# A change to a kernel

A Trainium2 kernel in raw Bass. Each change is traced through the code before it is run; then its result is given, and at the end why.

## The inputs

From the reference program:

~~~python
D_MODEL = 1024
BATCH = 1
SEQ = 2048
DEPTH = 1
DEC_BATCH = 1
DEC_SEQ = 32
PAST_LEN = 512
CHUNK = 64
MIX_WIDTH = D_MODEL
POOL_WIDTH = MIX_WIDTH // 2
POOL_WINDOWS = (2, 4, 8, 16)
POOL_GROUPS = len(POOL_WINDOWS)
POOL_GROUP_WIDTH = POOL_WIDTH // POOL_GROUPS
POOL_HIST = max(POOL_WINDOWS) - 1
SB_WIDTH = MIX_WIDTH - POOL_WIDTH
SB_HEAD_DIM = 64
SB_HEADS = SB_WIDTH // SB_HEAD_DIM
SB_SCALE = 1.0 / math.sqrt(SB_HEAD_DIM)
QBLOCK = 128
D_FF = int(math.ceil(8 * D_MODEL / 3 / 256)) * 256
DEEPNORM_ALPHA = (2 * DEPTH) ** 0.25
DEEPNORM_BETA = (8 * DEPTH) ** -0.25
LN_EPS = 1e-5
kernel_name = "pool_stickbreak_hybrid_stream_step"
_drawn_inputs = setup_inputs
def setup_inputs(seed: int = 0) -> dict:
    key = jax.random.key(seed)
    kk = jax.random.split(key, 20)
    f32 = jnp.float32
    nrm = lambda k, shape: jax.random.normal(k, shape, f32)
    v_col = jnp.concatenate([jnp.ones((POOL_WIDTH + 2 * SB_WIDTH,), f32),
                             jnp.full((SB_WIDTH,), DEEPNORM_BETA, f32)])
    return {
        "x_prompt": nrm(kk[0], (BATCH, SEQ, D_MODEL)),
        "x_sample": nrm(kk[1], (DEC_BATCH, DEC_SEQ, D_MODEL)),
        "cache_k": nrm(kk[2], (DEPTH, DEC_BATCH, PAST_LEN, SB_HEADS, SB_HEAD_DIM)),
        "cache_v": DEEPNORM_BETA * nrm(kk[3], (DEPTH, DEC_BATCH, PAST_LEN, SB_HEADS, SB_HEAD_DIM)),
        "state_pool": nrm(kk[4], (DEPTH, DEC_BATCH, POOL_HIST, POOL_WIDTH)),
        "c_prompt": nrm(kk[5], (BATCH, D_MODEL)),
        "c_sample": nrm(kk[6], (DEC_BATCH, D_MODEL)),
        "w_ada": 0.5 * D_MODEL ** -0.5 * nrm(kk[7], (DEPTH, D_MODEL, 6 * D_MODEL)),
        "b_ada": 0.02 * nrm(kk[8], (DEPTH, 6 * D_MODEL)),
        "w_in": D_MODEL ** -0.5 * nrm(kk[9], (DEPTH, D_MODEL, POOL_WIDTH + 3 * SB_WIDTH)) * v_col,
        "w_pool": POOL_GROUP_WIDTH ** -0.5 * nrm(kk[10], (DEPTH, POOL_GROUPS, POOL_GROUP_WIDTH, POOL_GROUP_WIDTH)),
        "pool_scale": 1.0 + 0.1 * nrm(kk[11], (DEPTH, POOL_WIDTH)),
        "w_o": DEEPNORM_BETA * MIX_WIDTH ** -0.5 * nrm(kk[12], (DEPTH, MIX_WIDTH, D_MODEL)),
        "ln1_g": 1.0 + 0.02 * nrm(kk[13], (DEPTH, D_MODEL)),
        "ln1_b": 0.02 * nrm(kk[14], (DEPTH, D_MODEL)),
        "w_gu": D_MODEL ** -0.5 * nrm(kk[15], (DEPTH, D_MODEL, 2 * D_FF)),
        "w_down": DEEPNORM_BETA * D_FF ** -0.5 * nrm(kk[16], (DEPTH, D_FF, D_MODEL)),
        "ln2_g": 1.0 + 0.02 * nrm(kk[17], (DEPTH, D_MODEL)),
        "ln2_b": 0.02 * nrm(kk[18], (DEPTH, D_MODEL)),
    }
def setup_inputs(seed=0):
    import zlib
    import numpy as np
    out = dict(_drawn_inputs(seed))
    spreads = {}
    factors = {'cache_k': 8.0,
     'cache_v': 7.297,
     'state_pool': 4.718,
     'pool_scale': 5.304,
     'ln1_g': 20.531,
     'ln1_b': 21.55,
     'ln2_g': 23.292,
     'ln2_b': 23.719,
     'w_gu': 3.612,
     'w_down': 3.615}
    for name, (base, spread) in spreads.items():
        noise = np.random.default_rng([zlib.crc32(name.encode()), seed]).standard_normal(out[name].shape)
        drawn = base * np.exp(spread * noise) if base else spread * noise
        out[name] = __import__('jax').numpy.asarray(drawn.astype(out[name].dtype))
    for name, factor in factors.items():
        out[name] = (out[name] * factor).astype(out[name].dtype)
    return out
~~~

## The kernel

This version passes the check below. Parts that the changes do not touch are left out, as marked.

~~~python
import concourse.bass as bass
from concourse import mybir
from contextlib import ExitStack
f32 = mybir.dt.float32
f16 = mybir.dt.float16
bf16 = mybir.dt.bfloat16
i32 = mybir.dt.int32
ALU = mybir.AluOpType
ACT = mybir.ActivationFunctionType
AX = mybir.AxisListType
RMAX = bass.bass_isa.ReduceOp.max
P = 128
D = 1024
KD = D // P
SEQ = 2048
NT = SEQ // P
# ... lines 17 to 26 left out
NF = FF // P
# ... lines 28 to 35 left out
def encoder_step(nc, x_prompt, x_sample, cache_k, cache_v, state_pool, c_prompt, c_sample,
# ... lines 37 to 41 left out
    with ctx:
        def sb(name, shape, dt):
            return ctx.enter_context(nc.sbuf_tensor(name, shape, dt))
        def sem(name):
            return ctx.enter_context(nc.semaphore(name))
# ... lines 47 to 52 left out
        gs_dram = nc.dram_tensor("gs_dram", (NF, P, 7, 2, 512), f16).ap()
# ... lines 54 to 68 left out
        def w32(at, n):
            assert at + n <= WORK, (at, n)
            return work[:, at:at + n]
# ... lines 72 to 75 left out
        C_SGU, C_SWD, C_SWO, C_SMIX = 5, 6, 7, 8
# ... lines 77 to 89 left out
        def c1(i, n=1):
            return col[:, i:i + n]
# ... lines 92 to 145 left out
        D_R = [w32(8192, 1024), w32(9216, 1024)]
        D_X1 = [w32(10240, 1024), w32(11264, 1024)]
        D_XH = [w32(12288, 1024), w32(13312, 1024)]
        D_HF = [w32(14352, 1024), w32(15376, 1024)]
        D_STAT = [w32(22544, 16), w32(22560, 16)]
        E_HID = w16(0, NF * 2 * 768).rearrange("p (j h t) -> p j h t", j=NF, h=2)
        E_X1 = [w32(16896 + 1024 * i, 1024) for i in range(3)]
# ... lines 153 to 161 stand in the diff
        E_SIG2 = w32(32944, 384)
        E_SUM = [w32(22576 + 384 * i, 384) for i in range(3)]
        E_DHL = [w16(at, 2048).rearrange("p (h n) -> p h n", h=2)
                 for at in (24624, 25648, 26672, 27696, 22576, 23600)]
        E_DRAW = [w32(28720 + 1024 * i, 1024) for i in range(3)] + [w32(22576, 1024), w32(23600, 1024)]
        E_TMP = w32(31792, 1024)
        E_SIG, E_T = w32(31792, 384), w32(32176, 384)
# ... lines 169 to 207 left out
            sem("ck_mm"), sem("ck_set"), sem("sz_mm"), sem("ssig"), sem("sprod"), sem("sat_mm"),
            sem("sat_set"), sem("so_mm"), sem("so_split"))
        gate_mm, gate_set = sem("gate_mm"), sem("gate_set")
        wo_raw = sem("wo_raw")
        wo_hi, wo_lo = sem("wo_hi"), sem("wo_lo")
        dx_in = [sem("dx_in0"), sem("dx_in1")]
        d_mm, d_mo, d_res, d_aggr1, d_rstd1 = sem("d_mm"), sem("d_mo"), sem("d_res"), sem("d_aggr1"), sem("d_rstd1")
# ... lines 215 to 221 stand in the diff
        t_sum, tok_sum, c_set, add_set = sem("t_sum"), sem("tok_sum"), sem("c_set"), sem("add_set")
        gs_stored, gs_in = sem("gs_stored"), [sem("gs_in0"), sem("gs_in1")]
        e_x1, y_stored = [sem(f"e_x1_{i}") for i in range(3)], [sem(f"y_stored{i}") for i in range(3)]
        e_mo, e_res, e_aggr, e_rstd, e_y = sem("e_mo"), sem("e_res"), sem("e_aggr"), sem("e_rstd"), sem("e_y")
        class Steps:
            def __init__(self, eng, sem_):
                self.eng, self.sem, self.n, self.reg, self.lo, self.per = eng, sem_, 0, None, 0, 0
# ... lines 229 to 243 left out
        def tile_cols(t):
            return slice(t * P, t * P + P) if t < NT else slice(SEQ, TOK)
# ... lines 246 to 268 left out
        def hid_n(grp, j, blk):
            return HID_AT[grp] + len(E_BLKS[grp]) * j + blk + 1
        def blk_width(grp, blk):
            return E_BLKS[grp][blk][1]
        def blk_cols(grp, blk):
            return E_BLKS[grp][blk][0] - E_BLKS[grp][0][0]
        LN2_TILES = [*range(14), NT, *range(14, NT)]
# ... lines 276 to 282 stand in the diff
        GS_MM = {key: at + 1 for at, key in enumerate(GS_STEPS)}
        def product_n(grp, q, j):
            return MM_AT[grp - 1] + GS_MM[q, j]
        def copy_n(grp, c, j):
            return 3 * NF * (grp - 1) + 3 * j + c
        def add_n(grp, a, j):
            return 2 * NF * (grp - 1) + 2 * j + a
# ... lines 290 to 316 left out
        w_gu_c = w_gu[0].rearrange("(k p) (w j n) -> j w p k n", p=P, w=2, n=P)
# ... lines 318 to 332 left out
        def _(sp):
# ... lines 334 to 338 left out
            def load_x(t):
                if t >= 8:
                    sp.wait_ge(a_tr, 8 * (t // 4 - 1))
                if t < NT:
# ... lines 343 to 365 left out
            for t in range(8, NT + 1, 2):
# ... lines 367 to 517 left out
            sp.dma_start(D_LN1[0], ln1_g[0:1, :].partition_broadcast(P)).then_inc(ln_in, 16)
            sp.wait_ge(wo_lo, KD)
            sp.dma_start(D_LN1[1], ln1_b[0:1, :].partition_broadcast(P)).then_inc(ln_in, 16)
            sp.wait_ge(av_mm, NTILE)
            sp.dma_start(D_X[1], xp_t[1]).then_inc(dx_in[1], 16)
            sp.dma_start(C_QS, q_s_dram.rearrange("h p t -> p h t")).then_inc(smp_in, 16)
            sp.dma_start(C_KS, k_s_dram.rearrange("h p t -> p h t")).then_inc(smp_in, 16)
            sp.dma_start(C_VN[0:TS, :], nv_s).then_inc(smp_in, 16)
# ... lines 526 to 535 stand in the diff
                sp.wait_ge(d_x1, t + 1)
                sp.dma_start(x1_t[t], D_X1[s]).then_inc(x1_stored[s], 16)
            for t in range(14):
                step_d(t, t % 2)
# ... lines 540 to 548 stand in the diff
            for t in (14, 15):
                sp.wait_ge(d_x1, t + 1)
                sp.dma_start(x1_t[t], D_X1[t % 2]).then_inc(x1_stored[t % 2], 16)
            sp.wait_ge(d_x1, 17)
# ... lines 553 to 571 stand in the diff
            def x1_in(n):
                tile = LN2_TILES[n]
                if n >= 3:
                    sp.wait_ge(y_stored[n % 3], 16 * (n // 3))
                if tile == NT:
                    sp.dma_start(E_X1[n % 3][0:TS, :], x1_dram[SEQ:TOK, :]).then_inc(e_x1[n % 3], 16)
                else:
                    sp.dma_start(E_X1[n % 3], x1_t[tile]).then_inc(e_x1[n % 3], 16)
            def y_out(n):
                tile = LN2_TILES[n]
                sp.wait_ge(e_y, n + 1)
                if tile == NT:
                    sp.dma_start(y_sample[0], E_X1[n % 3][0:TS, :]).then_inc(y_stored[n % 3], 16)
                else:
                    sp.dma_start(yp_t[tile], E_X1[n % 3]).then_inc(y_stored[n % 3], 16)
            for grp in range(3):
# ... lines 588 to 608 stand in the diff
                    if j in (15, 17, 19) and (15, 17, 19).index(j) < len(second):
# ... lines 610 to 616 stand in the diff
                    load_gs(0, 2, 5)
                    load_gs(0, 5, 7)
                    sp.wait_ge(wd_lo, g0 + 2 * NF)
                    load_gs(1, 0, 2)
                    load_gs(1, 2, 5)
                    load_gs(1, 5, 7)
            for n in (15, 16):
                y_out(n)
            for s in range(3):
                sp.wait_ge(y_stored[s], 16 * ((NT - s) // 3 + 1))
        @block.gpsimd
        def _(pool):
# ... lines 629 to 653 left out
            for t in range(NT + 1):
# ... lines 655 to 679 left out
            def head_split(blk, issued):
# ... lines 681 to 689 left out
                pool.tensor_tensor(dst[1], st, dst[0], ALU.subtract).then_inc(o_split, 1)
# ... lines 691 to 697 left out
                    head_split(blk, min(m + 1, NTILE))
                    blk += 1
            def rstd_d(ready, done, n, s):
                pool.wait_ge(ready, n)
                rstd(D_STAT[s]).then_inc(done, 1)
            def lo_d(t, s, rows=P):
                pool.wait_ge(d_hi, t + 1)
# ... lines 705 to 735 stand in the diff
                cols, n = blk_cols(grp, blk), blk_width(grp, blk)
                pool.wait_ge(hid_hi, hid_n(grp, j, blk))
                pool.tensor_tensor(E_HID[:, j, 1, cols:cols + n], E_H[:, 0:n], E_HID[:, j, 0, cols:cols + n],
                                   ALU.subtract).then_inc(hid_lo, 1)
            def lo_half(grp, j, half):
                cols, n = half_cols(grp, half), half_width(grp)
                full = (E_C2, E_C3)[half][:, 0:n]
                pool.wait_ge(hid_hi, half_n(grp, half, j))
                pool.tensor_tensor(E_HID[:, j, 1, cols:cols + n], full, E_HID[:, j, 0, cols:cols + n],
                                   ALU.subtract).then_inc(hid_lo, 1)
# ... lines 746 to 748 left out
            def token_sums(grp):
# ... lines 750 to 756 left out
                def split(q, k, full):
# ... lines 758 to 761 left out
                    return pool.tensor_tensor(lo, full, hi, ALU.subtract)
                pool.wait_ge(gu_mm, MM_AT[grp - 1])
                pool.wait_ge(wd_lo, 2 * NF * (grp - 1) + 2)
                for k in range(4):
# ... lines 766 to 770 left out
                    pool_step(x, s2, x, ALU.subtract)
                    own.done(split(3, k, x))
                    pool_step(s2, s1, s2, ALU.subtract)
                    own.done(split(2, k, s2))
                    pool_step(s1, part(4 + k, 0, 0), part(4 + k, 0, 1), ALU.add)
                    pool_step(s1, s1, s2, ALU.subtract)
                    own.done(split(4, k, s1))
                    own.wait()
                pool.memset(c1(C_SPARE), 0.0).then_inc(tok_sum, 1)
# ... lines 780 to 790 stand in the diff
                            rstd_e(6 * grp - 3 + j)
                        lo_half(grp, j, 1)
                        lo_half(grp, j, 0)
                if grp < 2:
                    token_sums(grp + 1)
                for n, slot in PASSES[2 * grp]:
                    rstd_e(n)
# ... lines 798 to 800 left out
        def _(act):
            act.wait_ge(ct_mm, 1)
            act.activation(A_CSIG, ps[:, 6, 0:16], ACT.Sigmoid).then_inc(ssig, 1)
            def modulate(src_bank, full, t, s, vec, group, done, rows=P):
                for k in range(KD):
                    ins = act.activation(full[:, k * P:k * P + rows],
                                         ps[:, src_bank + k // 4, (k % 4) * P:(k % 4) * P + rows], ACT.Identity,
# ... lines 808 to 810 left out
            def hi_part(t, full, full_done, hi_done, rows=P):
                act.wait_ge(full_done, t + 1)
                act.activation(hidden_t[:, :, 0, tile_cols(t)], full.rearrange("p (k t) -> p k t", k=KD)[:, :, 0:rows],
                               ACT.Identity).then_inc(hi_done, 1)
            def full_a(g, k):
# ... lines 816 to 819 left out
                act.activation(A_FULL[:, k // 2, k % 2, :], ps[:, 4 + k % 4, :], ACT.Identity,
                               scale=mod_t[:, 1, k, 0:1], bias=mod_t[:, 0, k, 0:1]).then_inc(a_full, 1)
            def high_a(g, q):
                act.wait_ge(a_full, 8 * g + 2 * q + 2)
                act.activation(hidden_t[:, 2 * q:2 * q + 2, 0, BLK * g:BLK * (g + 1)], A_FULL[:, q, :, :],
                               ACT.Identity).then_inc(a_hi, 1)
# ... lines 826 to 832 left out
            def sample_a():
                act.wait_ge(a_tr, 33)
                for k in range(KD):
                    ins = act.activation(A_SFULL[:, k, :], ps[:, 4, TS * k:TS * (k + 1)], ACT.Identity,
# ... lines 837 to 839 left out
                act.activation(hidden_t[:, :, 0, SEQ:TOK], A_SFULL, ACT.Identity).then_inc(a_hi, 1)
            act.wait_ge(mod_set, 1)
            def w_split(c, s):
                act.wait_ge(w_s, c + 1)
                act.activation(B_HL[s][:, 0:KD * P], B_RAW[s], ACT.Identity,
                               scale=c1(C_W + 2 * s)).then_inc(w_hi, 1)
            def evac_pool(c, s):
                for blk in range(5):
                    act.wait_ge(proj_mm, 5 * c + blk + 1)
                    n = PB if blk < 4 else PB - TS
                    if blk == 4:
                        act.activation(B_U[:, 2080:2080 + TS], ps[:, 4, n:PB], ACT.Identity, scale=c1(C_W + 2 * s + 1))
                    act.activation(B_U[:, 16 + PB * blk:16 + PB * blk + n], ps[:, blk, 0:n], ACT.Identity,
                                   scale=c1(C_W + 2 * s + 1)).then_inc(proj_out, 1)
            def evac(c, s, dst, blk):
                act.wait_ge(proj_mm, 5 * c + blk + 1)
                act.activation(dst[:, PB * blk:PB * (blk + 1)], ps[:, blk, 0:PB], ACT.Identity,
                               scale=c1(C_W + 2 * s + 1)).then_inc(proj_out, 1)
            def wpool_evac(g):
                for blk in range(5):
# ... lines 860 to 862 left out
                    act.activation(B_S[g % 2][:, BLK * blk:BLK * blk + n], ps[:, 5 + m % 2, 0:n], ACT.Identity,
# ... lines 864 to 878 left out
            def high_part(c, src):
                act.wait_ge(proj_out, 5 * c + 5)
                act.activation(B_THL[c % 2][:, 0, :], src[:, 0:SEQ], ACT.Identity,
# ... lines 882 to 891 left out
            def rows_out(m):
# ... lines 893 to 896 left out
                act.activation(B_STG[m % 4][0:rows, 0:n], ps[0:rows, 5 + m % 2, 0:n], ACT.Identity).then_inc(kvt_out, 1)
            for c in range(8, 16):
# ... lines 899 to 902 left out
                elif c > 9:
# ... lines 904 to 906 left out
                elif 12 <= c < 14:
                    act.wait_ge(k_stored[s], 64)
                elif c >= 14:
# ... lines 910 to 928 left out
            def plus(m):
# ... lines 930 to 934 left out
                elif u == 2 and j == 0:
# ... lines 936 to 939 left out
                if j == 0 and u in ADA_AT:
# ... lines 941 to 943 left out
                    act.activation(MOD_ROW, ps[:, 0, 256:512], ACT.Identity).then_inc(mod_new, 1)
# ... lines 945 to 950 left out
            def at_copy(k):
# ... lines 952 to 958 left out
                act.activation(C_AT[k % 4][:, j0:BLK], ps[:, 4 + k % 2, j0:BLK], ACT.Identity,
                               scale=c1(C_SMIX)).then_inc(at_act, 1)
            def head_low(blk, k):
# ... lines 962 to 964 left out
                act.activation(C_OLOW[0:HD, :], ps[HD:P, 6 + blk % 2, :], ACT.Identity).then_inc(o_low, 1)
            def pool_high(g, q):
# ... lines 967 to 971 left out
                act.activation(hidden_t[:, g, 0, at], C_POOL[:, at], ACT.Identity, scale=c1(C_SMIX)).then_inc(pool_hi, 1)
            def wo_high(k):
# ... lines 974 to 977 left out
                act.activation(D_WO[k][:, 0, :], D_RAW[k], ACT.Identity, scale=c1(C_SWO)).then_inc(wo_hi, 1)
# ... lines 979 to 1001 left out
                for dst, sc in ((C_SP[g], -SCALE), (C_SA[g], SCALE)):
                    act.activation(dst[:, 0:PAST], ps[:, 6, 0:PAST], ACT.Sigmoid, scale=sc).then_inc(ssig, 1)
                    act.activation(dst[:, PAST:PAST + TS], ps[:, 7, 0:TS], ACT.Sigmoid, scale=sc).then_inc(ssig, 1)
            def tile_d(t, s, first=False, rows=P, group=0):
                act.wait_ge(d_tr, t + 1)
                if not first:
                    act.wait_ge(d_lo, t - 1)
# ... lines 1009 to 1026 stand in the diff
                act.wait_ge(gu_mm, m)
                if m > 1:
                    act.wait_ge(hid_set, m - 1)
                if grp and j == 0 and blk == 0:
                    act.wait_ge(e_res, 6 * grp)
                act.activation(E_SIG[:, 0:n], ps[:, 2 * blk, 0:n], ACT.Sigmoid, scale=c1(C_F1)).then_inc(sig_set, 1)
                act.wait_ge(hid_set, m)
                act.activation(E_HID[:, j, 0, cols:cols + n], E_H[:, 0:n], ACT.Identity).then_inc(hid_hi, 1)
            def copy1(grp, j):
                n = half_width(grp)
                act.wait_ge(gu_mm, product_n(grp, 1, j))
                if j >= 2:
                    act.wait_ge(hid_set, half_n(grp, 0, j - 2))
                elif j == 1:
                    act.wait_ge(e_res, 6 * grp)
                act.activation(E_C1[j % 2][:, 0:n], ps[:, 3 * (j % 2), 0:n], ACT.Identity).then_inc(c_set, 1)
            def copy2(grp, j):
                n = half_width(grp)
                act.wait_ge(gu_mm, product_n(grp, 6, j))
                if j:
                    act.wait_ge(hid_lo, half_n(grp, 0, j - 1))
                act.activation(E_C2[:, 0:n], ps[:, 3 * (j % 2), 0:n], ACT.Identity).then_inc(c_set, 1)
            def copy3(grp, j):
                n = half_width(grp)
                act.wait_ge(gu_mm, product_n(grp, 7, j))
                if j:
                    act.wait_ge(hid_lo, half_n(grp, 1, j - 1))
                act.activation(E_C3[:, 0:n], ps[:, 3 * (j % 2), 0:n], ACT.Identity).then_inc(c_set, 1)
# ... lines 1055 to 1062 left out
            def sigmoid2(grp, j):
                n = half_width(grp)
                act.wait_ge(gu_mm, product_n(grp, 4, j))
                act.wait_ge(add_set, add_n(grp, 2, j))
                act.activation(E_SIG2[:, 0:n], ps[:, 3 * (j % 2), 0:n], ACT.Sigmoid, scale=c1(C_F1)).then_inc(sig_set, 1)
            def high_half(grp, j, half):
                n, cols = half_width(grp), half_cols(grp, half)
                act.wait_ge(hid_set, half_n(grp, half, j))
                act.activation(E_HID[:, j, 0, cols:cols + n], (E_C2, E_C3)[half][:, 0:n],
                               ACT.Identity).then_inc(hid_hi, 1)
            def load_dn(g):
                if g >= 3:
                    act.wait_ge(wd_lo, g - 2)
                j = g % NF
                act.dma_start(draw_home(g), w_down[0, P * j:P * (j + 1), :]).then_inc(wd_raw[g % 3], 16)
            def dn_split(g):
                act.wait_ge(wd_raw[g % 3], 16 * (g // 3 + 1))
                act.activation(E_DHL[slab_home(g)][:, 0, :], draw_home(g), ACT.Identity,
                               scale=c1(C_SWD)).then_inc(wd_hi, 1)
                if 2 <= g % (2 * NF) < 2 * NF - 2:
                    load_dn(g + 2)
            def gate_rows(b):
                act.wait_ge(gate_mm, b + 3)
                act.activation(E_G2[:, b, :], ps[:, 4 + 2 * b:6 + 2 * b, :].rearrange("p a n -> p (a n)"),
                               ACT.Identity).then_inc(gate_set, 1)
            for t in range(15):
                if t == 14:
                    act.wait_ge(so_mm, 2)
                    act.activation(E_TMP, ps[:, 6:8, :].rearrange("p a n -> p (a n)"), ACT.Identity).then_inc(parts_copied, 1)
# ... lines 1092 to 1103 stand in the diff
            def rest_of_slabs(g0):
                load_dn(g0 + 3)
                for g in range(g0 + 2, g0 + 2 * NF):
                    if g0 + 4 <= g < g0 + 2 * NF - 2:
                        act.wait_ge(dn_mm, slab_used(g - 4))
                    elif g == g0 + 2 * NF - 2 and g0 < 4 * NF:
# ... lines 1110 to 1144 stand in the diff
                g0 = 2 * NF * grp
                copy1(grp, 0)
                for j in range(NF):
                    if j:
                        high_half(grp, j - 1, 0)
                    if j == NF - 2:
                        load_dn(g0)
                        load_dn(g0 + 1)
                    sigmoid1(grp, j)
                    copy2(grp, j)
                    if j == NF - 1:
                        act.wait_ge(gu_mm, product_n(grp, 3, NF - 2))
# ... lines 1157 to 1160 left out
                    else:
                        load_dn(g0 + 2)
# ... lines 1163 to 1165 left out
                act.wait_ge(gu_mm, MM_AT[grp])
                rest_of_slabs(g0)
        @block.vector
        def _(v):
# ... lines 1170 to 1190 left out
            def xhat_a(t, rows=P):
                x, stat = A_X[t % 8][0:rows, :], A_STAT[t % 8][0:rows, :]
                v.wait_ge(a_rstd, t + 1)
                v.tensor_scalar(x, x, stat[:, 12:13], stat[:, 15:16], ALU.subtract, ALU.mult).then_inc(a_xhat, 1)
            def low_a(g, q):
                v.wait_ge(a_hi, 4 * g + q + 1)
                hi, lo = [hidden_t[:, 2 * q:2 * q + 2, half, BLK * g:BLK * (g + 1)] for half in range(2)]
                v.tensor_tensor(lo, A_FULL[:, q, :, :], hi, ALU.subtract).then_inc(a_lo, 1)
# ... lines 1199 to 1261 left out
            def prep_scale(c):
# ... lines 1263 to 1269 left out
                if 8 <= c < 12:
                    pair = c - 8
                    step(v.tensor_tensor(small[:, 83:84], c1(C_TF + pair), c1(C_TF + 4 + pair), ALU.mult))
                    for i, sign in enumerate((-SCALE, SCALE)):
                        own.done(v.tensor_scalar(c1(C_Z + 2 * pair + i), small[:, 83:84], sign, None, ALU.mult))
                v.tensor_tensor(c1(C_W + 2 * s + 1), c1(C_W + 2 * s + 1), c1(C_FH), ALU.mult).then_inc(w_s, 1)
            def prep_low(c):
                s = c % 2
                v.wait_ge(w_hi, c + 1)
                v.scalar_tensor_tensor(B_HL[s][:, KD * P:2 * KD * P], B_RAW[s], c1(C_W + 2 * s),
                                       B_HL[s][:, 0:KD * P], ALU.mult, ALU.subtract).then_inc(w_lo, 1)
            def pool_rows(g):
# ... lines 1282 to 1294 left out
                own.done(v.scalar_tensor_tensor(dst[:, first:UW], src[:, first:UW], 1.0 / win,
                                                B_U[:, first:UW], ALU.mult, ALU.subtract))
                step(v.tensor_tensor(dst[:, 16:first], src[:, 16:first], c1(C_INV, win - 1), ALU.mult))
                v.tensor_tensor(dst[:, 16:first], dst[:, 16:first], B_U[:, 16:first],
                                ALU.subtract).then_inc(pooled_set, 1)
# ... lines 1300 to 1306 left out
            def low_part(c, src):
                v.wait_ge(t_hi, c - 3)
                v.scalar_tensor_tensor(B_THL[c % 2][:, 1, :], src[:, 0:SEQ], c1(C_TS + c - 4), B_THL[c % 2][:, 0, :],
                                       ALU.mult, ALU.subtract).then_inc(t_lo, 1)
# ... lines 1311 to 1331 left out
            for g in range(4):
                for q in range(4):
                    t = 4 * g + 8 + q
                    if t <= NT:
                        stats_a(t, P if t < NT else TS)
# ... lines 1337 to 1339 left out
                    if t <= NT and (q == 3 or t == NT):
                        xhat_a(t, P if t < NT else TS)
            v.wait_ge(a_hi, 17)
            v.tensor_tensor(hidden_t[:, :, 1, SEQ:TOK], A_SFULL, hidden_t[:, :, 0, SEQ:TOK],
                            ALU.subtract).then_inc(a_lo, 1)
# ... lines 1345 to 1432 left out
            def pool_low(g, q):
# ... lines 1434 to 1438 left out
                v.scalar_tensor_tensor(hidden_t[:, g, 1, at], C_POOL[:, at], c1(C_SMIX), hidden_t[:, g, 0, at],
                                       ALU.mult, ALU.subtract).then_inc(pool_lo, 1)
            def wo_low(k):
                v.wait_ge(wo_hi, k + 1)
                v.scalar_tensor_tensor(D_WO[k][:, 1, :], D_RAW[k], c1(C_SWO), D_WO[k][:, 0, :],
                                       ALU.mult, ALU.subtract).then_inc(wo_lo, 1)
# ... lines 1445 to 1450 left out
            def fin_scales():
# ... lines 1452 to 1454 left out
                pow2(top[:, 0:3], c1(C_SGU, 3), c1(C_FGU, 3), 3)
# ... lines 1456 to 1506 left out
            def sample_out():
# ... lines 1508 to 1511 left out
                v.tensor_tensor(hidden_t[:, 4:8, 1, SEQ:TOK], st, hidden_t[:, 4:8, 0, SEQ:TOK],
                                ALU.subtract).then_inc(so_split, 1)
# ... lines 1514 to 1520 left out
            def front_d(t):
                s, rows, group = t % 2, P if t < NT else TS, t // NT
                r, bank0 = slice(0, rows), 2 * s if t < NT else 6
                v.wait_ge(d_mm, t + 1)
# ... lines 1525 to 1532 left out
            def xhat_d(t):
                s, r = t % 2, slice(0, P if t < NT else TS)
# ... lines 1535 to 1537 left out
                v.tensor_scalar(D_XH[s][r, :], D_X1[s][r, :], D_STAT[s][r, 12:13], D_STAT[s][r, 15:16],
                                ALU.subtract, ALU.mult).then_inc(d_xhat, 1)
            def back_d(t):
                s, rows = t % 2, P if t < NT else TS
# ... lines 1542 to 1544 left out
                    v.wait_ge(ln_in, 64)
                step(v.scalar_tensor_tensor(D_R[s][r, :], D_R[s][r, :], stat[r, 12:13], D_LN1[0][r, :],
                                            ALU.subtract, ALU.mult))
                if t >= 2:
                    v.wait_ge(x1_stored[s], 16 * (t // 2))
                    v.wait_ge(d_xhat, t - 1)
                v.scalar_tensor_tensor(D_X1[s][r, :], D_R[s][r, :], stat[r, 15:16], D_LN1[1][r, :],
                                       ALU.mult, ALU.add).then_inc(d_x1, 1)
# ... lines 1553 to 1566 stand in the diff
            for t in range(NT + 1):
                front_d(t)
                if t:
                    xhat_d(t - 1)
                back_d(t)
                if t in (0, 1):
                    keys_turned(2 * t)
                    keys_turned(2 * t + 1)
                if t in (3, 4):
                    sample_weights(t - 3)
                if t in (5, 6):
                    sample_turned(t - 5)
                if t == 7:
                    sample_out()
# ... lines 1581 to 1590 stand in the diff
                gate = ps[:, 2 * blk, 0:n]
                up = ps[:, 2 * blk + 1, 0:n]
                v.wait_ge(sig_set, m)
                step(v.scalar_tensor_tensor(E_T[:, 0:n], gate, c1(C_F1), E_SIG[:, 0:n], ALU.mult, ALU.mult))
                if m > 1:
                    v.wait_ge(hid_lo, m - 1)
                v.scalar_tensor_tensor(E_H[:, 0:n], up, c1(C_F2), E_T[:, 0:n],
                                       ALU.mult, ALU.mult).then_inc(hid_set, 1)
            def gate1(grp, j):
                n = half_width(grp)
                v.wait_ge(gu_mm, product_n(grp, 2, j))
# ... lines 1602 to 1609 left out
            def up2(grp, j):
                n = half_width(grp)
                v.wait_ge(gu_mm, product_n(grp, 5, j))
# ... lines 1613 to 1623 left out
            def hidden1(grp, j):
                n = half_width(grp)
                v.wait_ge(gu_mm, product_n(grp, 3, j))
# ... lines 1627 to 1630 left out
            def dn_low(g):
                v.wait_ge(wd_hi, g + 1)
                home = E_DHL[slab_home(g)]
                v.scalar_tensor_tensor(home[:, 1, :], draw_home(g), c1(C_SWD), home[:, 0, :],
                                       ALU.mult, ALU.subtract).then_inc(wd_lo, 1)
            SLOT_OF = dict(pair for tiles in PASSES for pair in tiles)
            def rows_of(n):
                return slice(0, TS if LN2_TILES[n] == NT else P)
            def summed(n):
                r, bank0 = rows_of(n), 2 * SLOT_OF[n]
                group = 1 if LN2_TILES[n] == NT else 0
                if LN2_TILES[n] == NT:
# ... lines 1643 to 1661 left out
            def normed(n):
                r = rows_of(n)
                x, stat = E_X1[n % 3][r, :], E_STAT[n % 3][r, :]
                v.wait_ge(e_rstd, n + 1)
                step(v.scalar_tensor_tensor(x, x, stat[:, 12:13], ln2_rows[r, 0, :], ALU.subtract, ALU.mult))
                v.scalar_tensor_tensor(x, x, stat[:, 15:16], ln2_rows[r, 1, :],
                                       ALU.mult, ALU.add).then_inc(e_y, 1)
            v.wait_ge(ln_in, 64)
            for grp in range(3):
# ... lines 1671 to 1687 stand in the diff
                            own.wait()
                        continue
                    gate1(grp, j)
                    gated1(grp, j)
                    if j < 3:
                        counted(6 * grp - 3 + j)
                    if j == NF - 1:
# ... lines 1695 to 1704 left out
                for j in range(NF):
                    dn_low(g0 + NF + j)
                    if j == 2:
                        for n in first:
                            if LN2_TILES[n] == NT:
# ... lines 1710 to 1724 left out
        def _(pe):
# ... lines 1726 to 1822 left out
            def turn_sample():
                pe.wait_ge(a_xhat, NT + 1)
# ... lines 1825 to 1900 left out
            def first_mix(k):
# ... lines 1902 to 1911 left out
                if k == KD - 1:
                    mm.then_inc(d_mm, 1)
# ... lines 1914 to 1989 left out
            def mix_out(t, s):
# ... lines 1991 to 2000 left out
                mm.then_inc(d_mm, 1)
# ... lines 2002 to 2022 left out
            for t in range(2, NT + 1):
                if t < NT:
# ... lines 2025 to 2038 left out
                    pe.wait_ge(so_split, 1)
                    gate_turn(1, 6)
            pe.wait_ge(parts_copied, 1)
            fold_sample(6, d_mm)
            bank_free = [(d_mo, NT - 1), (d_mo, NT), None, None]
            def free_banks(slot, after):
                pe.wait_ge(*bank_free[slot])
# ... lines 2046 to 2053 stand in the diff
                        for k in range(KD):
                            for wh, xh in TERMS:
                                mm = pe.matmul(ps[:, 2 * blk + w, 0:width], E_GHL[s][:, wh, w, k, :],
                                               hidden_t[:, k, xh, at:at + width],
                                               start=(k == 0 and (wh, xh) == (0, 0)),
                                               stop=(k == KD - 1 and (wh, xh) == TERMS[-1]))
                    mm.then_inc(gu_mm, 1)
                    if grp == 0 and j == 0:
                        turn(15 + blk, 1 - blk, D_XH, d_xhat, d_tr, 4, d_full, P if blk == 0 else TS)
            def product(grp, q, j):
# ... lines 2064 to 2069 left out
                elif q == 2 and j >= 2:
                    pe.wait_ge(add_set, add_n(grp, 1, j - 2))
                elif q == 5 and j >= 2:
                    pe.wait_ge(hid_set, half_n(grp, 0, j - 2))
                elif q in (6, 7, 4):
                    pe.wait_ge(c_set, copy_n(grp, {6: 1, 7: 2, 4: 3}[q], j))
                elif q == 3:
# ... lines 2077 to 2089 left out
                mm.then_inc(gu_mm, 1)
            def gate_turn2(b):
                pe.wait_ge(d_full, NT + 1)
                pe.wait_ge(d_mo, NT + 1)
# ... lines 2094 to 2098 left out
            def down(p):
                grp = p // 2
                nb = len(E_BLKS[grp])
                for j, i in down_steps(p):
                    n, slot = PASSES[p][i]
                    g, tile = NF * p + j, LN2_TILES[n]
                    rows = TS if tile == NT else P
# ... lines 2106 to 2114 left out
                    for half in range(2):
                        for term, (wh, xh) in enumerate(TERMS):
                            m = 3 * j + term
                            if tile == NT:
# ... lines 2119 to 2128 left out
            for grp in range(3):
# ... lines 2130 to 2132 left out
                elif grp == 1:
                    pe.wait_ge(d_hi, NT + 1)
                    pe.wait_ge(d_lo, NT + 1)
# ... lines 2136 to 2169 left out
~~~

## The check

Each version is built for the chip and then run in the instruction-level simulator with its race detector on. The run must end, and the outputs must be finite and agree with the reference within bounds. A version can fail by a data race, a semaphore race, a deadlock, NaN or inf, wrong values, a read of memory that it has not written, or a refusal by the build. The simulator fills memory that was never written with NaN and refuses most reads of bytes that still belong to an earlier tile.

## Change 1, to the kernel above

~~~diff
--- before.py
+++ after.py
@@ -153,9 +153,9 @@
         E_G2 = w32(19968, 2048).rearrange("p (b n) -> p b n", b=2)
         E_H = w32(22016, 384)
         E_STAT = [w32(22400 + 16 * i, 16) for i in range(3)]
-        E_GRAW = w32(22576, 2048)
+        E_GRAW = [w32(22576, 2048), w32(16896, 2048)]
         E_GHL = [w16(24624 + 2048 * s, 4096).rearrange("p (h w k n) -> p h w k n", h=2, w=2, k=KD) for s in range(2)]
-        E_TSUM = [w32(30768, 512), w32(31280, 512)]
+        E_TSUM = [w32(at, 512) for at in (30768, 31280, 18944, 19456)]
         E_THL = w16(28720, 4096).rearrange("p (q h n) -> p q h n", q=4, h=2)
         E_GS = [w16(24624 + 3584 * s, 7168).rearrange("p (q h k n) -> p q h k n", q=7, h=2, k=4) for s in range(2)]
         E_C1, E_C2, E_C3 = [w32(22016, 384), w32(31792, 384)], w32(32176, 384), w32(32560, 384)
@@ -215,7 +215,7 @@
         d_x1, d_aggr2, d_rstd2, d_xhat = sem("d_x1"), sem("d_aggr2"), sem("d_rstd2"), sem("d_xhat")
         x1_stored = [sem("x1_stored0"), sem("x1_stored1")]
         d_tr, d_full, d_hi, d_lo = sem("d_tr"), sem("d_full"), sem("d_hi"), sem("d_lo")
-        gu_raw, gu_hi, gu_lo = sem("gu_raw"), sem("gu_hi"), sem("gu_lo")
+        gu_raw, gu_hi, gu_lo = [sem("gu_raw0"), sem("gu_raw1")], sem("gu_hi"), sem("gu_lo")
         gu_mm, sig_set, hid_set, hid_hi, hid_lo = sem("gu_mm"), sem("sig_set"), sem("hid_set"), sem("hid_hi"), sem("hid_lo")
         wd_raw = [sem(f"wd_raw{i}") for i in range(3)]
         wd_hi, wd_lo, dn_mm = sem("wd_hi"), sem("wd_lo"), sem("dn_mm")
@@ -276,7 +276,18 @@
         PASSES = [((0, 3), (1, 0), (2, 1)), ((3, 2), (4, 3), (5, 1)), ((6, 3), (7, 0), (8, 1)),
                   ((9, 2), (10, 3), (11, 1)), ((12, 3), (13, 0), (14, 1)), ((15, 2), (16, 3))]
         GS_AT = {1: 0, 2: 1, 6: 2, 5: 3, 7: 4, 4: 5, 3: 6}
-        T_AT = (1, 0, 3, 2)
+        T_AT = (1, 0, 2, 3)
+        def graw_home(m):
+            return E_GRAW[0 if m == 0 or m % 2 else 1]
+        def raw_in(m):
+            home1 = m and m % 2 == 0
+            return gu_raw[1 if home1 else 0], 32 * (m // 2 if home1 else (m + 3) // 2 if m else 1)
+        def std_n(n):
+            return 5 * n - 3 if n else 1
+        def sum_n(m, i):
+            return (5 * m - 2 if m < NF else 5 * NF - 3) + i
+        def stored_n(m):
+            return 48 + 64 * m if m < NF else 64 * NF
         GS_STEPS = [(1, 0)] + [(q, j + (q == 1)) for j in range(NF) for q in (2, 6, 5, 7, 1, 4, 3)
                                if (q, j) != (1, NF - 1)]
         MM_AT = (2 * NF, 9 * NF, 16 * NF)
@@ -526,10 +537,10 @@
             sp.dma_start(C_CV, cache_v[0, 0].rearrange("(i p) h d -> p i (h d)", p=P)).then_inc(smp_in, 16)
             def load_dx(t, s):
                 sp.dma_start(D_X[s], xp_t[t]).then_inc(dx_in[s], 16)
-            def load_gu(c):
+            def load_gu(m):
                 for w in range(2):
-                    sp.dma_start(E_GRAW[:, 1024 * w:1024 * (w + 1)].rearrange("p (k n) -> p k n", k=KD),
-                                 w_gu_c[c, w]).then_inc(gu_raw, 16)
+                    sp.dma_start(graw_home(m)[:, 1024 * w:1024 * (w + 1)].rearrange("p (k n) -> p k n", k=KD),
+                                 w_gu_c[m % NF, w]).then_inc(raw_in(m)[0], 16)
             def step_d(t, s):
                 sp.wait_ge(d_res, t + 1)
                 load_dx(t + 2, s)
@@ -540,9 +551,8 @@
                 if t == 8:
                     sp.wait_ge(so_split, 1)
                     load_gu(0)
-                if t == 13:
+                if t == 12:
                     sp.wait_ge(gu_lo, 1)
-                    sp.wait_ge(t_sum, 4)
                     load_gu(1)
             sp.wait_ge(d_res, 15)
             sp.dma_start(D_X[0][0:TS, :], x_sample[0]).then_inc(dx_in[0], 16)
@@ -553,19 +563,25 @@
             sp.dma_start(x1_dram[SEQ:TOK, :], D_X1[0][0:TS, :]).then_inc(x1_stored[0], 16)
             sp.wait_ge(x1_stored[0], 9 * 16)
             sp.wait_ge(x1_stored[1], 8 * 16)
-            def next_gu(c):
-                sp.wait_ge(gu_lo, 5 * c - 4)
-                sp.wait_ge(t_sum, 4 * c)
-                load_gu(c)
-            def store_gs(n):
+            def next_gu(m):
+                if m == 2:
+                    sp.wait_ge(d_mm, NT + 1)
+                    sp.wait_ge(d_x1, NT + 1)
+                else:
+                    sp.wait_ge(gu_lo, std_n(m - 2))
+                    sp.wait_ge(t_sum, 4 * (m - 2))
+                load_gu(m)
+            def store_blocks(n):
                 half = E_GHL[n % 2].rearrange("p h w k n -> p h (w k n)")
-                sp.wait_ge(gu_lo, 5 * n + 5)
-                if n:
-                    sp.wait_ge(gs_stored, 64 * n)
                 sp.dma_start(gs_dram[n, :, 0], half[:, :, 0:512]).then_inc(gs_stored, 16)
                 sp.dma_start(gs_dram[n, :, 1], half[:, :, 512:1024]).then_inc(gs_stored, 16)
                 sp.dma_start(gs_dram[n, :, 6], half[:, :, 1536:2048]).then_inc(gs_stored, 16)
-                sp.dma_start(gs_dram[n, :, 2:6], E_THL).then_inc(gs_stored, 16)
+            def store_gs(m):
+                sp.wait_ge(gu_lo, sum_n(m, 3))
+                sp.wait_ge(gs_stored, stored_n(m - 1))
+                if m < NF:
+                    store_blocks(m)
+                sp.dma_start(gs_dram[m % NF, :, 2:6], E_THL).then_inc(gs_stored, 16)
             def load_gs(j, first, last):
                 sp.dma_start(E_GS[j % 2][:, first:last].rearrange("p q h k n -> p q h (k n)"),
                              gs_dram[j, :, first:last]).then_inc(gs_in[j % 2], 16)
@@ -588,21 +604,24 @@
                 n0, g0 = 6 * grp, 2 * NF * grp
                 for c in range(NF):
                     if grp == 0:
-                        store_gs(c)
-                        if c + 2 < NF:
+                        if c == 0:
+                            store_blocks(0)
+                        if c + 2 <= NF:
                             next_gu(c + 2)
+                        store_gs(c + 1)
                     elif c + 2 < NF:
                         for q, first, last in ((2, 0, 2), (7, 2, 5), (3, 5, 7)):
                             sp.wait_ge(gu_mm, product_n(grp, q, c))
                             load_gs(c + 2, first, last)
                     if grp and 3 <= c < 6:
                         y_out(n0 - 3 + c - 3)
-                    if 8 <= c < 11:
-                        if grp == 0 and c == 8:
-                            sp.wait_ge(d_x1, NT + 1)
-                            sp.wait_ge(gu_mm, 1)
+                    if grp and 8 <= c < 11:
                         x1_in(n0 + c - 8)
                 first, second = PASSES[2 * grp], PASSES[2 * grp + 1]
+                if grp == 0:
+                    sp.wait_ge(gu_mm, 2 * NF)
+                    for n in range(3):
+                        x1_in(n)
                 for j in range(NF):
                     if j in (8, 10, 13):
                         y_out(first[(8, 10, 13).index(j)][0])
@@ -610,7 +629,7 @@
                         x1_in(second[(15, 17, 19).index(j)][0])
                 if grp < 2:
                     if grp == 0:
-                        sp.wait_ge(gs_stored, 64 * NF)
+                        sp.wait_ge(gs_stored, stored_n(NF))
                     sp.wait_ge(dn_mm, slab_used(g0 + 2 * NF - 4))
                     load_gs(0, 0, 2)
                     sp.wait_ge(dn_mm, slab_used(g0 + 2 * NF - 3))
@@ -705,31 +724,24 @@
                 pool.tensor_tensor(hidden_t[:, :, 1, tile_cols(t)],
                                    D_HF[s].rearrange("p (k t) -> p k t", k=KD)[:, :, 0:rows],
                                    hidden_t[:, :, 0, tile_cols(t)], ALU.subtract).then_inc(d_lo, 1)
-            def weight_sums(n, pair):
-                b11, b21, b12, b22 = [E_GRAW[:, 512 * i:512 * (i + 1)] for i in range(4)]
+            def weight_sums(m, pair):
+                b11, b21, b12, b22 = [graw_home(m)[:, 512 * i:512 * (i + 1)] for i in range(4)]
                 if pair == 0:
-                    pool.wait_ge(gu_raw, 32 * (n + 1))
-                    if n:
-                        pool.wait_ge(gu_lo, 5 * n)
+                    pool.wait_ge(*raw_in(m))
+                    if m > 1:
+                        pool.wait_ge(gu_lo, sum_n(m - 1, 3))
                     pool.tensor_tensor(E_TSUM[0], b12, b11, ALU.subtract).then_inc(t_sum, 1)
-                    pool.wait_ge(t_sum, 4 * n + 1)
+                    pool.wait_ge(t_sum, 4 * m - 3)
                     pool.tensor_tensor(E_TSUM[1], b22, E_TSUM[0], ALU.subtract).then_inc(t_sum, 1)
                 else:
-                    pool.wait_ge(t_sum, 4 * n + 2)
-                    pool.wait_ge(gu_lo, 5 * n + 2)
-                    pool.tensor_tensor(E_TSUM[0], b21, E_TSUM[1], ALU.subtract).then_inc(t_sum, 1)
-                    pool.wait_ge(t_sum, 4 * n + 3)
-                    pool.wait_ge(gu_lo, 5 * n + 3)
-                    pool.tensor_tensor(E_TSUM[1], b22, b12, ALU.subtract).then_inc(t_sum, 1)
+                    pool.tensor_tensor(E_TSUM[2], b22, b12, ALU.subtract).then_inc(t_sum, 1)
+                    pool.wait_ge(t_sum, 4 * m - 2)
+                    pool.tensor_tensor(E_TSUM[3], b21, E_TSUM[1], ALU.subtract).then_inc(t_sum, 1)
             for t in range(NT + 1):
                 rstd_d(d_aggr1, d_rstd1, t + 1, t % 2)
                 if t >= 2:
                     lo_d(t - 2, t % 2)
                 rstd_d(d_aggr2, d_rstd2, t + 1, t % 2)
-                if t == 12:
-                    weight_sums(0, 0)
-                if t == 14:
-                    weight_sums(0, 1)
             lo_d(15, 1)
             lo_d(16, 0, TS)
             def lo_hid(grp, j, blk):
@@ -780,11 +792,9 @@
             for grp in range(3):
                 for j in range(NF):
                     if grp == 0:
-                        if j + 1 < NF:
-                            weight_sums(j + 1, 0)
+                        weight_sums(j + 1, 0)
                         lo_hid(grp, j, 0)
-                        if j + 1 < NF:
-                            weight_sums(j + 1, 1)
+                        weight_sums(j + 1, 1)
                         lo_hid(grp, j, 1)
                     else:
                         if j < 3:
@@ -1009,18 +1019,18 @@
                 modulate(4, D_HF[s], t, s, 3, group, d_full, rows)
                 hi_part(t, D_HF[s], d_full, d_hi, rows)
             def gu_split(n, s, used):
-                act.wait_ge(gu_raw, 32 * (n + 1))
+                act.wait_ge(*raw_in(n))
                 if used is not None:
                     act.wait_ge(gu_mm, used)
-                    act.wait_ge(gs_stored, 64 * (n - 1))
-                act.activation(E_GHL[s][:, 0, :, :, :].rearrange("p w k n -> p (w k n)"), E_GRAW, ACT.Identity,
+                    act.wait_ge(gs_stored, stored_n(n - 2))
+                act.activation(E_GHL[s][:, 0, :, :, :].rearrange("p w k n -> p (w k n)"), graw_home(n), ACT.Identity,
                                scale=c1(C_SGU)).then_inc(gu_hi, 1)
-            def sum_split(n, pair):
+            def sum_split(m, pair):
                 for i in range(2 * pair, 2 * pair + 2):
-                    act.wait_ge(t_sum, 4 * n + i + 1)
-                    if n and i == 0:
-                        act.wait_ge(gs_stored, 64 * n)
-                    act.activation(E_THL[:, T_AT[i], 0, :], E_TSUM[i % 2], ACT.Identity,
+                    act.wait_ge(t_sum, 4 * m - 3 + i)
+                    if m > 1 and i == 0:
+                        act.wait_ge(gs_stored, stored_n(m - 1))
+                    act.activation(E_THL[:, T_AT[i], 0, :], E_TSUM[i], ACT.Identity,
                                    scale=c1(C_SGU)).then_inc(gu_hi, 1)
             def hidden(grp, j, blk):
                 m, n, cols = hid_n(grp, j, blk), blk_width(grp, blk), blk_cols(grp, blk)
@@ -1092,12 +1102,8 @@
                 tile_d(t, t % 2, t < 2)
                 if t in (1, 2):
                     sample_sigmoids(t - 1)
-                if t == 9:
-                    gu_split(0, 0, None)
-                if t == 13:
-                    sum_split(0, 0)
-                if t == 14:
-                    sum_split(0, 1)
+                if t in (9, 12):
+                    gu_split(t // 3 - 3, t // 3 - 3, None)
             def first_slabs(g0):
                 dn_split(g0)
                 dn_split(g0 + 1)
@@ -1110,35 +1116,33 @@
                         act.wait_ge(tok_sum, g0 // (2 * NF) + 1)
                     dn_split(g)
             for j in range(NF):
-                if j + 1 < NF:
-                    gu_split(j + 1, (j + 1) % 2, 2 * j if j else None)
+                if j == 0:
+                    tile_d(15, 1, False, P, 0)
+                elif j + 1 < NF:
+                    gu_split(j + 1, (j + 1) % 2, 2 * j)
                 else:
-                    act.wait_ge(gu_lo, 5 * NF - 4)
-                    act.wait_ge(t_sum, 4 * NF)
+                    act.wait_ge(gu_lo, std_n(NF - 1))
+                    act.wait_ge(t_sum, 4 * (NF - 1))
                     load_dn(0)
                     load_dn(1)
-                if j == 0:
-                    tile_d(15, 1, False, P, 0)
                 hidden(0, j, 0)
                 if j == 0:
                     tile_d(16, 0, False, TS, 1)
-                if j + 1 < NF:
-                    sum_split(j + 1, 0)
-                else:
+                sum_split(j + 1, 0)
+                if j + 1 == NF:
                     act.wait_ge(gu_mm, 2 * NF - 2)
-                    act.wait_ge(gs_stored, 64 * (NF - 1))
+                    act.wait_ge(gs_stored, stored_n(NF - 2))
                     first_slabs(0)
-                    act.wait_ge(gs_stored, 64 * NF)
-                    load_dn(2)
                 hidden(0, j, 1)
-                if j + 1 < NF:
-                    sum_split(j + 1, 1)
+                sum_split(j + 1, 1)
                 if j == 0:
                     act.wait_ge(x1_stored[0], 144)
                     act.wait_ge(x1_stored[1], 128)
                     act.wait_ge(d_x1, NT + 1)
                 if j in (1, 2):
                     gate_rows(j - 1)
+            act.wait_ge(gs_stored, stored_n(NF))
+            load_dn(2)
             act.wait_ge(gu_mm, MM_AT[0])
             rest_of_slabs(0)
             for grp in (1, 2):
@@ -1553,14 +1557,14 @@
                 v.wait_ge(d_x1, t + 1)
                 stats(D_X1[s], stat, rows, d_aggr2)
             def gu_low(n, s):
-                v.wait_ge(gu_hi, 5 * n + 1)
-                v.scalar_tensor_tensor(E_GHL[s][:, 1, :, :, :].rearrange("p w k n -> p (w k n)"), E_GRAW, c1(C_SGU),
+                v.wait_ge(gu_hi, std_n(n))
+                v.scalar_tensor_tensor(E_GHL[s][:, 1, :, :, :].rearrange("p w k n -> p (w k n)"), graw_home(n), c1(C_SGU),
                                        E_GHL[s][:, 0, :, :, :].rearrange("p w k n -> p (w k n)"),
                                        ALU.mult, ALU.subtract).then_inc(gu_lo, 1)
-            def sum_low(n, pair):
+            def sum_low(m, pair):
                 for i in range(2 * pair, 2 * pair + 2):
-                    v.wait_ge(gu_hi, 5 * n + i + 2)
-                    v.scalar_tensor_tensor(E_THL[:, T_AT[i], 1, :], E_TSUM[i % 2], c1(C_SGU), E_THL[:, T_AT[i], 0, :],
+                    v.wait_ge(gu_hi, sum_n(m, i))
+                    v.scalar_tensor_tensor(E_THL[:, T_AT[i], 1, :], E_TSUM[i], c1(C_SGU), E_THL[:, T_AT[i], 0, :],
                                            ALU.mult, ALU.subtract).then_inc(gu_lo, 1)
             gate_rows(0, 4)
             v.wait_ge(gate_set, 1)
@@ -1581,10 +1585,8 @@
                 if t == 9:
                     gate_rows(1, 6)
                     v.wait_ge(gate_set, 2)
-                if t == 11:
-                    gu_low(0, 0)
-                if t in (14, 15):
-                    sum_low(0, t - 14)
+                if t in (12, 15):
+                    gu_low(t // 3 - 4, t // 3 - 4)
             xhat_d(NT)
             def hidden(grp, j, blk):
                 m, n = hid_n(grp, j, blk), blk_width(grp, blk)
@@ -1671,17 +1673,15 @@
                 g0 = 2 * NF * grp
                 for j in range(NF):
                     if grp == 0:
-                        if j + 1 < NF:
+                        if 0 < j < NF - 1:
                             gu_low(j + 1, (j + 1) % 2)
                         hidden(0, j, 0)
-                        if j + 1 < NF:
-                            sum_low(j + 1, 0)
-                        else:
+                        sum_low(j + 1, 0)
+                        if j == NF - 1:
                             dn_low(0)
                             dn_low(1)
                         hidden(0, j, 1)
-                        if j + 1 < NF:
-                            sum_low(j + 1, 1)
+                        sum_low(j + 1, 1)
                         if j == 0:
                             for s in range(3):
                                 own.done(v.memset(E_STAT[s], 1.0))
@@ -2046,8 +2046,8 @@
                 bank_free[slot] = after
             def gate_up(grp, j):
                 n, s = NF * grp + j, j % 2
-                pe.wait_ge(gu_hi, 5 * n + 1)
-                pe.wait_ge(gu_lo, 5 * n + 1)
+                pe.wait_ge(gu_hi, std_n(n))
+                pe.wait_ge(gu_lo, std_n(n))
                 for blk, (at, width) in enumerate(E_BLKS[grp]):
                     free_banks(blk, (hid_set, hid_n(grp, j, blk)))
                     for w in range(2):
~~~

### Trace

1. The diff, in order.
 - Buffers: `E_GRAW` becomes two homes, work columns 22576..24624 and 16896..18944. `E_TSUM` becomes four, with new ones at 18944 and 19456, ending at 19968.
 - `gu_raw` becomes two semaphores. `T_AT` becomes (1,0,2,3). New helpers: `graw_home`, `raw_in`, `std_n`, `sum_n`, `stored_n`.
 - SP: `load_gu(1)` moves from t=13 to t=12; `store_blocks` is new, `next_gu` and `store_gs` are rewritten; `x1_in(0..2)` moves after `gu_mm >= 2*NF`.
 - Pool: `weight_sums(m)` for m=1..NF moves into the group 0 loop; the calls in the tile loop go.
 - ACT: `gu_split` at t=9 and t=12; `sum_split(j+1)`; `load_dn(2)` moves after the loop.
 - Vector: `gu_low(0)` at t=12, `gu_low(1)` at t=15; `sum_low(j+1)`.
 - PE: the waits use `std_n`.

2. Sizes. D_FF = ceil(2730.67/256)*256 = 2816, so NF = 22. Column map: `E_X1` is 16896..19968, `E_G2` 19968..22016, `E_STAT` ends at 22448. Home 1 plus the two new `E_TSUM` tiles fill exactly the three `E_X1` slots. No space grows.

3. Counters. ACT's `gu_hi` order: split 0 (1), split 1 (2), then j=0 emits sums of m=1 (3..6), j=1 split 2 (7), sums m=2 (8..11), and so on. `std_n(0)=1`, `std_n(1)=2`, `std_n(2)=7`: they match. `sum_n(1,0)=3`, `sum_n(2,0)=8`: they match. For j=20, `gu_split(21)` is `std_n(21)=102`, and sums m=21 are 103..106 with `sum_n(21,0)=103`. For j=21 no split; sums m=22 are 107..110, and `sum_n(22,0)=5*22-3=107`. Vector's `gu_lo` runs gu_low(0), gu_low(1), sum 1, gu_low(2) at j=1, in the same order. `t_sum` for m holds 4m-3..4m.

4. Raw loads. Homes: m=0 in home 0, m=1 home 0, m=2 home 1, m=3 home 0, m=22 home 1. `raw_in`: m=0 gives 32; m=1 gives 32*2=64; m=3 gives 96; m=21 gives 32*12=384, the twelfth load of home 0 (0,1,3,...,21). Home 1: m=2 gives 32, m=22 gives 352, the eleventh load. `load_gu(22)` reads `w_gu_c[0]`, the column block of slab 0, so slab 0's sums come last. Waits on a shared semaphore: `load_gu(1)` follows `gu_lo >= 1`, which follows the full 32; next home-0 loads follow `gu_lo >= std_n(m-2)`, also behind the earlier full count. No two loads of one home are in flight.

5. Does home 0 get overwritten early? For m=3, `next_gu` waits `gu_lo >= std_n(1)=2` and `t_sum >= 4`: gu_low(1) and sums of m=1 read home 0. The ACT split precedes gu_low. For m=2 into home 1: columns 16896..18944 in phase D. `D_HF` is 14352..16400, `D_STAT` 22544, so which names sit at 16896..19968 in phase D is partly left out (`D_WO`, `D_LN1`, `D_RAW`). The waits are `d_mm >= 17` and `d_x1 >= 17`, which end PE's reads of `D_WO` for mixing and the vector's reads of `D_LN1`. The old `x1_in` waited `d_x1 >= 17` and `gu_mm >= 1`; since PE is in order, `gu_mm` 1 implied all D matmuls done. `d_mm` 17 comes from `fold_sample`, issued after every mixing matmul, and matmuls complete in order.

6. Do the new `E_TSUM[2]`, `[3]` at 18944..19968 get written too early by Pool? `weight_sums(1,0)` waits only `raw_in(1)` = 64, and writes `E_TSUM[0]`, `[1]` at 30768, 31280, as the old version wrote at t=12. `weight_sums(1,1)` writes `E_TSUM[2]`, after `lo_hid(0,0,0)` on Pool, which waits `hid_hi >= 1`. That follows `gu_mm >= 1`, after all mixing matmuls; the vector's `hidden(0,0,0)` follows `back_d(16)` in program order and its completed waits. So the region is out of use by matmul and by the vector.

7. `E_TSUM` reuse. `weight_sums(m,0)` for m>1 waits `gu_lo >= sum_n(m-1,3)`; m=2 gives 6, the last sum of m=1. This covers all four tiles, since the vector's sum_low reads last and ACT's copy precedes it. Inside: `E_TSUM[1]` waits `t_sum >= 4m-3`. `E_TSUM[3] = b21 - E_TSUM[1]` waits `t_sum >= 4m-2`, so [1] is written. But `t_sum` 4m-2 is the second increment; Pool's third may complete independently: E_TSUM[2] is issued with no wait after [1].

8. Is that a semaphore race? `t_sum` increments come only from Pool. Between second ([1]) and third ([2]) stands `lo_hid`, which waits on `hid_hi` and is not a wait on [1] itself. The old code waited before every op. The third's increment could meet `4m-2` if [1] were unfinished. The GPSIMD queue is strict FIFO per Q7, and an instruction completes only when all eight cores have signalled; each core does its share in order, so completions come in order. Moreover, ACT's `sum_split(m,0)` waits `t_sum >= 4m-2` but is placed after `hidden(0,j,0)`, so it gives no help before Pool's third op. Same-engine increments in order is how the passing `token_sums` and other counters behave (`own.done(split(...))` in series). Also the fourth, [3], waits for 4m-2 only, while [2] may be running: disjoint outputs, fine. Consumer of 4m-1 is `E_TSUM[2]`, in order.

9. Values and `T_AT`. Old order: i=0 b12-b11 → slot 1; i=1 b22-S0 → slot 0; i=2 b21-S1 → slot 3; i=3 b22-b12 → slot 2. New: i=2 is b22-b12 → `T_AT[2]=2`, i=3 is b21-S1 → `T_AT[3]=3`. Same slots. The DMA stores `E_THL` in `2:6` of `m % NF`: slab 0 for m=22.

10. `E_THL` versus `D` data and `E_GHL[1]`. `E_GHL[1]` is 26672..28720, `E_THL` 28720..30768. `gu_split(1)` now writes 26672..28720 at t=12, and `gu_low(1)` at t=15; before, the write came after t=14, at j=0 of the group 0 loop. Who used 26672..28720 during D tiles 12..16? The aliases are in left-out lines (`D_LN1`, `D_WO`, `C_*`). `ACT` at t=14 writes `E_TMP` at 31792..32816, disjoint. The old version wrote `E_THL` at t=13 and `E_GHL[0]` at t=9 under the same kind of conditions, so C-phase names there are long over except those of the sample, whose end is `so_mm`/`so_split`. `load_gu(0)` waits `so_split >= 1` at t=8, and `gu_split(0)`, `(1)` follow that load, so the sample path has ended before either split. `sample_out` is the vector's t=7 work and the vector's `so_split` closes it. The remaining reader, ACT's `E_TMP` copy, is not in this range.

11. Deadlock trial at t=12. SP at t=12 first runs step_d(12), then waits `gu_lo >= 1`: gu_low(0) on the vector after `back_d(12)`. SP's step_d(12) needs `d_res >= 13` and `d_x1 >= 13`, both before `back_d(12)` ends. The vector's gu_low(0) needs `gu_hi >= 1`, ACT's t=9. ACT at t=12 after tile_d(12) waits raw 64, hence gu_low(0). tile_d(12) needs `d_tr >= 13`, from PE after `xhat_d(12)`, which the vector runs in t=13. ACT's tile 13 is delayed until load 1 lands; the vector's front_d(13) and (14) wait on `d_mm`; SP issues `load_gu(1)` without depending on ACT's work at t=12 or later. Vector t=15 waits `gu_hi >= 2`. ACT reaches that given tile_d(12) and the load. No cycle. Back_d(14) on the vector may wait `d_xhat` only.

12. Last D tiles. ACT at loop j=0 has tile_d(15) first, then `hidden(0,0,0)`, then tile_d(16). tile_d(15) needs `d_tr >= 16`, which PE issues in gate_up(0,0) after blk 0: `turn(15+blk,...)`. `gate_up` waits `std_n(0)=1` only, so PE proceeds. `turn(15)` writes through bank 4, waits `d_xhat`, `d_full`; ACT has done tile 14. Good. gate_up(0,1) needs `gu_lo >= 2`: vector's t=15, done.

13. Group 0 SP order. c=0: `store_blocks(0)` without a `gu_lo` wait: SP earlier waited `gu_lo >= 1` at t=12, so slab 0 is complete. Then `next_gu(2)`; then `store_gs(1)`: `gu_lo >= sum_n(1,3)=6`, `gs_stored >= stored_n(0)=48`, stores 4 DMAs, reaching 112 = `stored_n(1)`=48+64. c=20: `next_gu(22)` waits `std_n(20)=97`, `t_sum >= 80`. c=21: `store_gs(22)`: `gs_stored >= stored_n(21)=1392`, one DMA, 1408 = 64*22 = `stored_n(22)`. Increments match.

14. Cycle in group 0. ACT j=1 `gu_split(2,0,used=2)`: raw home 1 of 32, `gu_mm >= 2`, `gs_stored >= 48`; no dependency on ACT ahead. `sum_split(2,0)` waits `gs_stored >= 112`, needing `gu_lo` 6, from vector j=0. ACT j=2, `gu_split(3)`: raw 96; SP c=1 `next_gu(3)` waits gu_lo 2 and `t_sum >= 4`, both earlier. SP then `store_gs(2)` waits `gu_lo >= sum_n(2,3)=11`, from trip j=1. c=2 `next_gu(4)` waits `gu_lo >= 7`, `t_sum >= 8`: trip j=1. ACT j=3 needs raw of 4. No cycle.

15. `gs_stored` waits with sum of several DMAs: `stored_n(n-2)`, for n=3 is `stored_n(1)=112`. Could DMAs of a later store fill it? Each `store_gs` waits for the previous total first, so at most one batch is in flight; `store_blocks(0)` stands alone until 48. Closed.

16. `E_GHL` overwriting: `gu_split(n)` overwrites slab n-2 after `gu_mm >= 2(n-1)` and the store of n-2. At n=2 gu_mm 2 is gate_up(0,0). Right.

17. The end of group 0. ACT j=21 prefix waits `gu_lo >= std_n(21)=102` and `t_sum >= 84`, then `load_dn(0)`, `load_dn(1)` into `draw_home`, whose homes are `E_DRAW`: 28720.., 22576, 23600 columns. Home 0 of m=21 is free by those waits; `E_THL` and `E_TSUM[0..1]` at 28720..31792 are `E_DRAW[0..2]`. `draw_home` itself is left out, but `load_dn(2)` formerly waited for `gs_stored >= 64*NF`, so slabs 0 and 1 take 22576 and 23600, and `load_dn(2)` takes a column range over `E_TSUM[0..1]`. It now comes after the loop, with the same wait. `first_slabs(0)` writes `E_DHL` homes: 24624.., 25648 belong to `E_GHL[0]` (slab 20); waits `gu_mm >= 42` and `gs_stored >= stored_n(20)=1328`. SP's slab-20 store is complete then.

18. Does `first_slabs` deadlock with the last sums? `load_dn(2)` left `first_slabs`' neighbour and now awaits m=22, whose `sum_split(22,1)` precedes it on ACT. Vector j=21: `sum_low(22,0)`, `dn_low(0)`, `dn_low(1)`, `hidden`, `sum_low(22,1)`. Orders agree with ACT. Pool j=21 `weight_sums(22,0)` reads home 1. `rest_of_slabs(0)` and `load_dn(3)` come later still; `load_dn(g+2)` inside `dn_split` needs g>=2. Fine.

19. `x1_in(0..2)` into 16896..19968: SP comes here after `store_gs(22)` waited `gu_lo >= 110`, so home 1 and `E_TSUM[2..3]` reads are done, all of Pool's included. `E_TSUM[0..1]` and `E_THL` are covered by the `gs_stored` wait. `y_out` then uses the `E_X1` slots. In groups 1 and 2, `if grp and 8 <= c < 11` keeps the original calls. Nothing waits on `e_x1` before the down pass.

20. Weighing. The riskiest new access is the `load_gu(2)` write into home 1 over phase D columns, closed by `d_mm >= NT + 1` and `d_x1 >= NT + 1`, with `sum_n(m-1,3)` closing the reuse of the sums. Step 8 leaves one thin spot: Pool's third increment of `t_sum` without a wait on the second; in-order completion on one engine covers it. Left-out aliases at 26672..28720 and 16896..19968 stay a residual risk. The forecast is that the version passes.

Verdict before the run: it passes the check (chance of passing: 73 in 100).

### Result

The version passed the check. It also gave the right result on a Trainium2 chip.

## Why change 1 passed

A near version failed with a semaphore race:

~~~text
SemaphoreRace: SP (I-531) increments semaphore 223:gu_raw from 96 to 112 and is not ordered after Activation (I-5951)'s wait for it >= 96, which can be met by SP (I-521) (incremented it to 80), SP (I-522) (incremented it to 96) and also by SP (I-522) (incremented it to 96) and this update: on hardware the wait may pass after either.
~~~

From that version to this one:

~~~diff
--- before.py
+++ after.py
@@ -216,5 +216,5 @@
         x1_stored = [sem("x1_stored0"), sem("x1_stored1")]
         d_tr, d_full, d_hi, d_lo = sem("d_tr"), sem("d_full"), sem("d_hi"), sem("d_lo")
-        gu_raw, gu_hi, gu_lo = sem("gu_raw"), sem("gu_hi"), sem("gu_lo")
+        gu_raw, gu_hi, gu_lo = [sem("gu_raw0"), sem("gu_raw1")], sem("gu_hi"), sem("gu_lo")
         gu_mm, sig_set, hid_set, hid_hi, hid_lo = sem("gu_mm"), sem("sig_set"), sem("hid_set"), sem("hid_hi"), sem("hid_lo")
         wd_raw = [sem(f"wd_raw{i}") for i in range(3)]
@@ -280,4 +280,7 @@
         def graw_home(m):
             return E_GRAW[0 if m == 0 or m % 2 else 1]
+        def raw_in(m):
+            home1 = m and m % 2 == 0
+            return gu_raw[1 if home1 else 0], 32 * (m // 2 if home1 else (m + 3) // 2 if m else 1)
         def std_n(n):
             return 5 * n - 3 if n else 1
@@ -538,5 +541,5 @@
                 for w in range(2):
                     sp.dma_start(graw_home(m)[:, 1024 * w:1024 * (w + 1)].rearrange("p (k n) -> p k n", k=KD),
-                                 w_gu_c[m % NF, w]).then_inc(gu_raw, 16)
+                                 w_gu_c[m % NF, w]).then_inc(raw_in(m)[0], 16)
             def step_d(t, s):
                 sp.wait_ge(d_res, t + 1)
@@ -725,5 +728,5 @@
                 b11, b21, b12, b22 = [graw_home(m)[:, 512 * i:512 * (i + 1)] for i in range(4)]
                 if pair == 0:
-                    pool.wait_ge(gu_raw, 32 * (m + 1))
+                    pool.wait_ge(*raw_in(m))
                     if m > 1:
                         pool.wait_ge(gu_lo, sum_n(m - 1, 3))
@@ -1017,5 +1020,5 @@
                 hi_part(t, D_HF[s], d_full, d_hi, rows)
             def gu_split(n, s, used):
-                act.wait_ge(gu_raw, 32 * (n + 1))
+                act.wait_ge(*raw_in(n))
                 if used is not None:
                     act.wait_ge(gu_mm, used)
~~~

The easiest place to break was counting raw weight loads now that two can be in flight. `next_gu(3)` waits only `gu_lo >= std_n(1) = 2` and `t_sum >= 4`, which speak of load 1, so SP may issue load 3 while load 2 is landing.

The near version counted both on one `gu_raw`. ACT's `gu_split(2, ...)` waited 32 * 3 = 96. The message says SP (I-521) and (I-522) raise it to 80 and 96, and I-531 raises it from 96 to 112. At 32 a load, issued in order, the first two are load 2 and I-531 is the first half of load 3. Part of load 3 could stand in for part of load 2. The DMA page gives the rule: two DMAs in flight on one semaphore can satisfy a wait before the earlier has landed, so each slot needs its own.

Here `raw_in` gives each home its own semaphore: load 2 is 32 on the second, load 3 is 96 on the first. Within a home, `sp.wait_ge(gu_lo, std_n(m - 2))` orders the next load after the vector's `gu_low` of the previous one, hence after ACT's wait, and `sp.wait_ge(t_sum, 4 * (m - 2))` after Pool's. Load 1 follows `gu_lo >= 1`; load 2 is the first on its semaphore.

The trace in hindsight. The forecast was right. Step 4 decided it: it recounted `raw_in` (96 for load 3, 384 for load 21, 352 for load 22) and found no two loads of one home in flight, so no two loads in flight count on one semaphore, as loads 2 and 3, of different homes, did in the near version. The last step named another access as riskiest, the write of load 2 into home 1.

Step 11 is false in "Back_d(14) on the vector may wait `d_xhat` only": it also waits `x1_stored[0]` for 112, which SP's stores of the seven even tiles 0 to 12, all issued before SP stops on `gu_lo`, meet. The conclusion survives.

Steps 5, 10 and 17 rested partly on left-out aliases and `draw_home`. The pass settles those doubts for the check, and step 8's doubt over `t_sum`; the chip run gave the right result.

To carry over. When a change gives a DMA stream a second buffer, check whether the next load can be issued before the previous load has landed. If it can, and a wait is for the first load's count alone, so that part of the second can stand in for part of the first, the two loads need separate semaphores, each with its own count and a wait that orders reuse of that buffer.
